# A change to a kernel

A Trainium2 kernel in raw Bass. Each change is traced through the code before it is run; then its result is given, and at the end why.

## The inputs

From the reference program:

~~~python
D_MODEL = 1024
BATCH = 1
SEQ = 256
DEPTH = 1
NSA_HEADS = 8
NSA_KV_GROUPS = 2
NSA_HEAD_DIM = 64
NSA_HEADS_PER_GROUP = NSA_HEADS // NSA_KV_GROUPS
NSA_WIDTH = NSA_HEADS * NSA_HEAD_DIM
NSA_KV_WIDTH = NSA_KV_GROUPS * NSA_HEAD_DIM
CMP_LEN = 32
CMP_STRIDE = 16
SLC_LEN = 64
SLC_TOPN = 16
WINDOW = 512
Q_BLOCK = 128
ROPE_THETA = 500000.0
ROPE_DIM = NSA_HEAD_DIM // 4
HG_HEADS = 4
HG_KEY_DIM = 128
HG_VAL_DIM = 128
HG_WIDTH = HG_HEADS * HG_VAL_DIM
HG_CHUNK = 64
N_GROUPS = 4
EXPERTS_PER_GROUP = 8
N_EXPERTS = N_GROUPS * EXPERTS_PER_GROUP
TOP_K_IN_GROUP = 2
D_FF_EXPERT = 512
RMS_EPS = 1e-6
NEG_INF = -1e30
FORCE_SCORE = 1e4
IN_SPLITS = [NSA_WIDTH, 6 * NSA_KV_WIDTH, 3 * NSA_HEADS,
             HG_HEADS * HG_KEY_DIM, HG_HEADS * HG_KEY_DIM, HG_WIDTH, HG_WIDTH, 2 * D_MODEL]
IN_COLS = sum(IN_SPLITS)
D_MIX = D_MODEL
D_ATTN = D_MIX // 2
D_SSM = D_MIX - D_ATTN
ATTN_HEADS = 4
ATTN_QK_DIM = D_ATTN // (2 * ATTN_HEADS)
ATTN_V_DIM = D_ATTN // ATTN_HEADS
def setup_inputs(seed=0):
    out = dict(first_inputs(seed))
    for name, value in second_inputs(seed + 1).items():
        if name != "x":
            out[name + "_2"] = value
    return out
def setup_inputs(seed=0):
    import zlib
    import numpy as np
    out = dict(_drawn_inputs(seed))
    spreads = {}
    factors = {'attn_norm': 4.212,
     'cmp_pos': 3.187,
     'hg_norm': 3.736,
     'b_grp': 8.0,
     'b_rtr': 7.124,
     'final_norm': 4.387,
     'b_ada_2': 3.291,
     'norm1_g_2': 8.0,
     'lq1_2': 6.937,
     'lk1_2': 5.326,
     'lk2_2': 5.032,
     'subln_g_2': 64.0,
     'ssm_a_re_2': 64.0,
     'ssm_a_im_2': 43.472,
     'ssm_log_dt_2': 47.2,
     'ssm_b_re_2': 58.976,
     'ssm_b_im_2': 64.0,
     'ssm_c_re_2': 54.888,
     'ssm_c_im_2': 53.912,
     'b_glu_2': 177.66,
     'norm2_g_2': 19.895,
     'b_router_2': 49.611,
     'b1_2': 33.774,
     'b2_2': 200.0,
     'final_g_2': 175.103,
     'ffn_norm': 2.928}
    for name, (base, spread) in spreads.items():
        noise = np.random.default_rng([zlib.crc32(name.encode()), seed]).standard_normal(out[name].shape)
        drawn = base * np.exp(spread * noise) if base else spread * noise
        out[name] = jnp.asarray(drawn.astype(out[name].dtype))
    for name, factor in factors.items():
        out[name] = (out[name] * factor).astype(out[name].dtype)
    return out
~~~

## The kernel

This version passes the check below. Parts that the changes do not touch are left out, as marked.

~~~python
import numpy as np
import concourse.bass as bass
from concourse import mybir
from contextlib import ExitStack
F32 = mybir.dt.float32
I32 = mybir.dt.int32
ALU = mybir.AluOpType
ACT = mybir.ActivationFunctionType
AX = mybir.AxisListType
T, D = 256, 1024
NT = T // 128
KC = D // 128
# ... lines 13 to 23 left out
WIDTHS = [("ident", 128), ("ones", 128), ("iota", 64), ("before", 128), ("causal", 128),
# ... lines 25 to 27 left out
          ("lvl", LEVELS * 128), ("tie32", 1024)]
# ... lines 29 to 33 left out
def constants():
# ... lines 35 to 40 left out
    put("ones", np.ones((128, 128)))
# ... lines 42 to 49 left out
    put("lvl", np.stack(lv, 1).reshape(128, -1))
# ... lines 51 to 70 left out
def bass_block_pair(nc, A, out):
    top = ExitStack()
    with top:
        def sbuf(ctx, name, shape, dt=F32):
            return ctx.enter_context(nc.sbuf_tensor(name, shape, dt))
# ... lines 76 to 78 left out
        def S(name):
            if name not in sems:
                sems[name] = cleared.pop() if cleared else top.enter_context(nc.semaphore(name))
            return sems[name]
# ... lines 83 to 90 left out
        CS = sbuf(top, "CS", [128, CO["lvl"][0]])
        ring = sbuf(top, "ring", [128, RING, UNIT])
        X = sbuf(top, "X", [128, NT, D])
        hn = sbuf(top, "hn", [128, NT, KC, 128])
        hT = sbuf(top, "hT", [128, KC, T])
        grow = sbuf(top, "grow", [128, D])
        st = sbuf(top, "st", [128, 8])
        junk = sbuf(top, "junk", [128, D])
        ps = top.enter_context(nc.psum_tensor("ps", [128, 8, 512], F32))
        def K(name, parts=128):
            o, w = CO[name]
            return CS[0:parts, o:o + w]
        ident = K("ident")
        ring_ready = [S(f"ring_ready{j}") for j in range(RING)]
        units_used = S("units_used")
        units = []
        def cols(w, c0, c1):
            return [(w[0].rearrange("(p t) n -> p t n", t=KC)[:, :, c0:c1], KC, c1 - c0)]
        def rows(w, t0, t1, nt):
            n = w.shape[-1]
# ... lines 111 to 133 stand in the diff
        units += rows(A["w_br_nsa"], 0, 4, 4)
        K_OUT = len(units)
        units += rows(A["w_out"], 0, 4, 8) + rows(A["w_out"], 4, 8, 8)
# ... lines 137 to 149 left out
        def load_unit(sp, k):
# ... lines 151 to 159 left out
            elif k >= K_MOE2:
# ... lines 161 to 165 left out
        def unit_arrived(pe, k):
            pe.wait_ge(ring_ready[k % RING], 16 * (k // RING + 1))
        def unit(k):
            n, w = units[k][1:]
            return ring[:, k % RING, 0:n * w].rearrange("p (t n) -> p t n", t=n)
# ... lines 171 to 183 left out
        def chain(eng, name):
            s, n = S(name), chains.setdefault(name, [0])
            def link(ins):
                n[0] += 1
                ins.then_inc(s, 1)
                eng.wait_ge(s, n[0])
            return link
        chains = {}
        class Norm:
            def __init__(self, tag, shift=None):
                self.tag, self.shift = tag, shift
                self.sq, self.sd, self.rt = S(tag + "_squares"), S(tag + "_variance"), S(tag + "_root")
                self.hn, self.tr, self.ev = S(tag + "_normed"), S(tag + "_transposed"), S(tag + "_hT")
# ... lines 197 to 199 left out
            def act(self, a):
                self.act_root(a)
                for t in range(KC):
# ... lines 203 to 206 left out
            def dve_stats(self, v, link):
                for i in range(NT):
                    link(nc.vector.tensor_tensor_reduce(out=junk[:], in0=X[:, i, :], in1=X[:, i, :], scale=1.0,
# ... lines 210 to 214 left out
            def dve(self, v, link):
                self.dve_stats(v, link)
                for i in range(NT):
                    o = hn[:, i].rearrange("q t p -> q p t")
                    x = X[:, i, :].rearrange("q (p t) -> q p t", t=KC)
                    g = grow[:].rearrange("q (p t) -> q p t", t=KC)
                    ins = nc.vector.scalar_tensor_tensor(out=o, in0=x, scalar=st[:, 4 + i:5 + i], in1=g,
                                                         op0=ALU.mult, op1=ALU.mult)
                    if self.shift is not None:
                        link(ins)
                        b = self.shift.rearrange("q (p t) -> q p t", t=KC)
                        ins = nc.vector.tensor_tensor(o, o, b, ALU.add)
                    ins.then_inc(self.hn, 1)
            def pe(self, pe):
                for t in range(KC):
# ... lines 230 to 236 left out
        p1 = ExitStack()
        qkv = sbuf(p1, "qkv", [128, NT, C_HQ])
        hgi = sbuf(p1, "hgi", [128, NT, 512])
        hgg = sbuf(p1, "hgg", [128, NT, 512])
        mrg = sbuf(p1, "mrg", [128, NT, 2 * D])
        hqT = sbuf(p1, "hqT", [128, 4, T])
# ... lines 243 to 249 stand in the diff
        mf = mrg[:].rearrange("p i c -> p (i c)")
        pos2, lbn = mf[0:32, 0:128], mf[0:8, 128:256]
        hnf = hn[:].rearrange("p i t q -> p (i t q)")
# ... lines 253 to 267 left out
        kdup = junk[:].rearrange("p (i a b c) -> p i a b c", i=2, a=4, b=2)
# ... lines 269 to 272 left out
        onsa = junk[:].rearrange("p (i c) -> p i c", i=2)
# ... lines 274 to 280 left out
        osq = hfT[:].rearrange("p (i a) t -> p i (a t)", i=2)
        hst = sm[:, 480:504]
        lb, oml = sm[:, 504:508], sm[:, 508:512]
        ohn = bsum.rearrange("p (i c) -> p i c", i=2)
# ... lines 285 to 291 stand in the diff
            "nsa_roped", "qkT_done", "qkT_kept", "cmp_inT", "cmp_inT_kept", "shortT", "shortT_kept"))
        s_blk, s_cmp, s_kcd, s_kct, s_kctk = (S(n) for n in ("blocks_built", "compressed", "kcmp_roped", "kcmpT_done", "kcmpT_kept"))
        s_sc, s_scs, s_sce, s_pc, s_pct, s_pctk = (S(n) for n in (
            "cmp_scores", "cmp_shifted", "cmp_exp", "cmp_probs", "cmp_probsT", "cmp_probsT_kept"))
# ... lines 296 to 301 stand in the diff
            "hg_out", "hg_squares", "hg_variance", "hg_root", "hg_normed", "hg_gated", "hg_outT", "hg_outT_kept", "hg_bound"))
        b_h, b_hm, b_m, b_mx, b_t, b_tk, b_o, b_x = (S(n) for n in (
            "hg_branch", "hg_branch_gated", "nsa_branch", "mixed", "mixedT", "mixedT_kept", "out_proj", "x1"))
        DEST = [hfT, hqT, (qkv, 0, 512), (qkv, 512, 1024), (qkv, 1024, C_HQ), (hgi, 0, 512), (hgg, 0, 512),
                (mrg, 1024, 1536), (mrg, 1536, 2048), (mrg, 0, 512), (mrg, 512, 1024)]
        STEPS = [(i, ty) for i in range(NT) for ty in range(2)]
        def bc(ap, shape):
            return ap.to_broadcast(shape)
        def follow(steps, order=ORDER):
            for word in order.split():
                name, n = word.rstrip("0123456789"), word.lstrip("ABCDEFGHIJKLMNOPQRSTUVWXYZabcdefghijklmnopqrstuvwxyz")
                if name in steps:
                    steps[name](int(n)) if n else steps[name]()
        def rope(eng, link, t1, t2, cos, sin, shape, tmp):
# ... lines 316 to 318 left out
            kw = dict(zip(names, shape[1:]))
# ... lines 320 to 326 left out
        with nc.Block() as block:
# ... lines 328 to 337 left out
                sp.dma_start(Wc[64:128], A["w_cmp_v"][0].rearrange("(l d) e -> d l e", l=32)).then_inc(s_wc, 16)
                for k in range(5, K_MOE1 + 4):
                    load_unit(sp, k)
            @block.gpsimd
# ... lines 342 to 351 stand in the diff
                    q = qkv[:, i, 0:512].rearrange("p (h d) -> p h d", h=8)
                    link(rope(ng, link, q[:, :, 0:8], q[:, :, 8:16], bc(cos, [128, 8, 8]), bc(sin, [128, 8, 8]), [128, 8, 8], rtmp))
                    for c in (768, 1024):
                        k = qkv[:, i, c:c + 128].rearrange("p (h d) -> p h d", h=2)
                        link(rope(ng, link, k[:, :, 0:8], k[:, :, 8:16], bc(cos, [128, 2, 8]), bc(sin, [128, 2, 8]), [128, 2, 8], rtmp))
                for i in range(NT):
                    for ty in range(2):
                        src = qkv[:, i, 768 + 256 * ty:768 + 256 * ty + 128].rearrange("p (g a d) -> p g a d", g=2, a=1)
                        link(ng.tensor_copy(kdup[:, i, 2 * ty:2 * ty + 2], bc(src, [128, 2, 2, 64])))
# ... lines 361 to 364 left out
            def _(v):
                link = chain(v, "v_chain")
                nv = nc.vector
# ... lines 368 to 373 stand in the diff
                    dv = Dl.rearrange("p (n k) -> p n k", k=2 * half)
                    ref = bc(bv[:, :, half - 1:half], [128, 512 // half, half])
                    nv.tensor_tensor(dv[:, :, half:], bv[:, :, half:], ref, ALU.subtract)
                    nv.tensor_tensor(dv[:, :, 0:half], ref, bv[:, :, 0:half], ALU.subtract).then_inc(h_d, 1)
                def Hpre():
# ... lines 379 to 383 left out
                    v.wait_ge(s_pev, kept("F1"))
# ... lines 385 to 389 left out
                    for h in range(4):
                        ins = nv.tensor_tensor_scan(bsum[:, h * T:h * T + T], bc(K("ones")[:, 0:1], [128, T]), hfT[:, h], 0.0, ALU.mult, ALU.add)
                    link(ins)
                    exponents(0)
                def H(n):
                    if n <= LEVELS:
# ... lines 396 to 400 left out
                        v.wait_ge(s_pev, kept("F3"))
# ... lines 402 to 413 left out
                    m = ident if n == 0 else lvl[:, (n - 1) * 128:n * 128]
                    m = bc(m.rearrange("p (a t) -> p a t", a=1), [128, 4, 128])
# ... lines 416 to 426 left out
                def Ho():
# ... lines 428 to 432 left out
                    for i in range(NT):
                        r = bc(hst[:, 16 + 4 * i:20 + 4 * i].rearrange("p (h n) -> p h n", n=1), [128, 4, 128])
                        o = ohn[:, i].rearrange("p (h c) -> p h c", h=4)
                        nv.tensor_tensor(o, ps[:, i, :].rearrange("p (h c) -> p h c", h=4), r, ALU.mult).then_inc(h_n, 1)
                def Hgate():
# ... lines 438 to 440 left out
                def Nkv():
                    v.wait_ge(s_tvk, 1)
                    v.wait_ge(s_rope, 1)
                    for g in range(2):
                        for a in range(2):
                            src = kvT[:, g, 16 * a:16 * a + 240].rearrange("p (n b) -> p b n", b=16)
                            po = posT[:, 16 * a:16 * a + 16].rearrange("p (b n) -> p b n", n=1)
                            nv.tensor_tensor(blkT[:, 16 * a:16 * a + 16, g, 0:NCMP], src, bc(po, [128, 16, NCMP]),
                                             ALU.add).then_inc(s_blk, 1)
                def Ncmp():
# ... lines 451 to 455 left out
                    link(rope(nv, link, kc[:, 0:8], kc[:, 8:16], K("ccos", 64), K("csin", 64), [64, 8], rtmp))
                    nv.tensor_copy(kcd.rearrange("p (a d) -> p a d", a=2),
                                   bc(kc.rearrange("p (a d) -> p a d", a=1), [64, 2, 64])).then_inc(s_kcd, 1)
                def Nsc():
                    v.wait_ge(s_sc, 1)
                    for i in range(NT):
                        add = K("cadd")[:, i * 16:i * 16 + 16].rearrange("p (a n) -> p a n", a=1)
                        for par in range(2):
                            o = Sc[:, i].rearrange("p (a b) n -> p a b n", b=2)[:, :, par, :]
                            ins = nv.tensor_tensor(o, ps[:, 4 + par, i * 64:i * 64 + 64].rearrange("p (a n) -> p a n", a=4),
                                                   bc(add, [128, 4, 16]), ALU.add)
# ... lines 467 to 470 left out
                    nv.tensor_tensor(S16, S16, bc(mx.rearrange("p (h n) -> p h n", n=1), [128, 16, NCMP]),
# ... lines 472 to 479 left out
                    link(nv.tensor_tensor(S16, S16, bc(su.rearrange("p (h n) -> p h n", n=1), [128, 16, NCMP]), ALU.mult))
                    for i in range(NT):
                        for g in range(2):
                            mul = K("cmul")[:, i * 16:i * 16 + NCMP].rearrange("p (a n) -> p a n", a=1)
                            nv.tensor_tensor(Pc[:, i, :, g, 0:NCMP], Sc[:, i, 4 * g:4 * g + 4, 0:NCMP],
                                             bc(mul, [128, 4, NCMP]), ALU.mult).then_inc(s_pc, 1)
                def M(n):
# ... lines 487 to 493 left out
                    ca = K("causal").rearrange("p (a k) -> p a k", a=1)
                    ins = nv.tensor_tensor(P8[:, :, nk - 128:nk], src[:, :, nk - 128:nk], bc(ca, [128, 8, 128]), ALU.add)
# ... lines 496 to 505 left out
                    nv.tensor_tensor(P8, P8, bc(w8.rearrange("p (h n) -> p h n", n=1), [128, 8, nk]), ALU.mult).then_inc(s_p, 1)
                def Bh(i):
                    v.wait_ge(b_h, i + 1)
                    v.wait_ge(s_gate, 2)
                    nv.tensor_tensor(mrg[:, i, D:], mrg[:, i, D:], ps[:, 6:8, :].rearrange("p b c -> p (b c)"), ALU.mult).then_inc(b_hm, 1)
                def Bn():
                    v.wait_ge(s_gate, 3)
                    v.wait_ge(b_hm, 2)
                    for i in range(NT):
                        v.wait_ge(b_m, i + 1)
                        link(nv.tensor_tensor(mrg[:, i, 0:D], mrg[:, i, 0:D], ps[:, 4 + 2 * i:6 + 2 * i, :].rearrange("p b c -> p (b c)"), ALU.mult))
                        nv.tensor_tensor(mrg[:, i, 0:D], mrg[:, i, 0:D], mrg[:, i, D:2 * D], ALU.add).then_inc(b_mx, 1)
                    v.wait_ge(s_x, 32)
                    for i in range(NT):
# ... lines 520 to 526 stand in the diff
                a.dma_start(grow[:], A["attn_norm"].to_broadcast([128, D])).then_inc(s_grow, 16)
                a.dma_start(cv[:], A["c_2"][0].rearrange("(p t) -> p t", t=KC)).then_inc(s_c, 16)
                a.dma_start(CS[:], A["cst"][:, 0:CO["lvl"][0]]).then_inc(s_cst, 16)
                a.dma_start(lvl[:], A["cst"][:, CO["lvl"][0]:CO["tie32"][0]]).then_inc(s_lvl, 16)
                a.wait_ge(s_c, 16)
# ... lines 532 to 538 stand in the diff
                def F(n):
                    u, h = divmod(n, 2)
                    m = kept(f"F{n}")
                    a.wait_ge(s_proj, m)
# ... lines 543 to 550 left out
                    ins.then_inc(s_pev, 1)
                    if h:
                        a.sem_inc(units_used, 1)
                def Hpre():
# ... lines 555 to 562 left out
                def H(n):
# ... lines 564 to 566 left out
                def Ho():
# ... lines 568 to 573 left out
                def Gate():
                    a.wait_ge(s_pev, kept("F13"))
                    na.activation(qkv[:, :, C_GATE:C_HQ], qkv[:, :, C_GATE:C_HQ], ACT.Sigmoid)
                    na.activation(hgg[:], hgg[:], ACT.Silu).then_inc(s_gate, 1)
                def SigH():
                    a.wait_ge(s_pev, kept("F17"))
                    na.activation(mrg[:, :, D:], mrg[:, :, D:], ACT.Sigmoid).then_inc(s_gate, 1)
                def SigN():
                    a.wait_ge(s_pev, kept("F21"))
                    na.activation(mrg[:, :, 0:D], mrg[:, :, 0:D], ACT.Sigmoid).then_inc(s_gate, 1)
                def Nqk():
# ... lines 585 to 588 left out
                def Nkv():
                    a.wait_ge(s_tv, 1)
                    na.activation(kvT[:], ps[:, 2, :].rearrange("p (a q) -> p a q", a=2), ACT.Copy).then_inc(s_tvk, 1)
                def Nkc():
                    a.wait_ge(s_kct, 1)
                    na.activation(kcT, ps[:, 3, 0:64], ACT.Copy).then_inc(s_kctk, 1)
                def Nsc():
# ... lines 596 to 598 left out
                def Npc():
# ... lines 600 to 602 left out
                def Ht():
# ... lines 604 to 608 left out
                def M(n):
# ... lines 610 to 617 left out
                def Q(n):
# ... lines 619 to 631 left out
                def Nout():
# ... lines 633 to 635 left out
                def Bn():
                    a.wait_ge(b_m, 2)
                    a.dma_start(grow[:], A["ffn_norm"].to_broadcast([128, D])).then_inc(s_grow, 16)
                    for t in range(4):
# ... lines 640 to 663 stand in the diff
                    n0.pe(pe)
                    pe.wait_ge(s_short, 64)
                    nt.transpose(ps[:, 4, 0:32], pos2, K("ident", 32)[:, 0:32])
                    nt.transpose(ps[:, 4, 32:40], lbn, K("ident", 8)[:, 0:8]).then_inc(s_sh, 1)
                    pe.wait_ge(n0.ev, 4)
                def F(n):
# ... lines 670 to 672 left out
                    m = kept(f"F{n}")
                    k = PLACE[f"F{n}"]
                    unit_arrived(pe, k)
                    w = unit(k)
                    width = units[k][2]
                    if m > 2:
                        pe.wait_ge(s_pev, m - 2)
                    if type(DEST[u]) is tuple:
                        for t in range(KC):
                            ins = nt.matmul(ps[:, 6 + m % 2, 0:width], hT[:, t, h * 128:h * 128 + 128],
                                            w[:, t, :], start=t == 0, stop=t == KC - 1)
                    else:
                        for cb in range(2):
                            c = (2 * h + cb) * 128
                            for t in range(KC):
                                ins = nt.matmul(ps[:, 6 + m % 2, cb * 256:cb * 256 + 256], w[:, t, c:c + 128], hT[:, t, :],
                                                start=t == 0, stop=t == KC - 1)
                    ins.then_inc(s_proj, 1)
                def H(n):
                    pe.wait_ge(h_f, 1)
                    pe.wait_ge(s_pev, kept("F3"))
# ... lines 694 to 709 left out
                def Ho():
                    pe.wait_ge(h_am, LEVELS + 2)
                    pe.wait_ge(s_pev, kept("F11"))
# ... lines 713 to 719 left out
                def Ht():
# ... lines 721 to 726 left out
                def Nqk():
# ... lines 728 to 737 left out
                def Nkv():
# ... lines 739 to 743 left out
                def Ncmp():
# ... lines 745 to 753 left out
                def Nkc():
                    pe.wait_ge(s_kcd, 1)
                    nt.transpose(ps[:, 3, 0:64], kcd, K("ident", 64)[:, 0:64]).then_inc(s_kct, 1)
                def Nsc():
# ... lines 758 to 765 left out
                def Npc():
# ... lines 767 to 771 left out
                def M(n):
# ... lines 773 to 784 left out
                    if ty == 0:
                        pe.wait_ge(h_tk, 2)
                        for r in range(4):
                            o = ps[:, i, :].rearrange("p (g r d) -> p g r d", g=2, r=4)[:, :, r, :]
                            nt.matmul(o, PcT[:, i, r, :], vcb.rearrange("p (g d) -> p g d", g=2), start=r == 0, stop=False,
                                      skip_group_check=True)
                def Q(n):
# ... lines 792 to 799 left out
                    for s8 in range(8):
                        h = 2 * (s8 % 4) + s8 // 4
                        for kb in range(i + 1):
                            c = 896 + 256 * ty + (h // 4) * 64
                            ins = nt.matmul(ps[:, i, h * 64:h * 64 + 64], PT[:, kb, s8, :], qkv[:, kb, c:c + 64],
                                            start=False, stop=(ty == 1 and s8 == 7 and kb == i), skip_group_check=True)
                    ins.then_inc(s_pv, 1)
                def Bh(i):
                    unit_arrived(pe, K_BR_HG)
                    pe.wait_ge(s_pev, kept("F21"))
                    if i:
                        pe.wait_ge(b_hm, 1)
                    for h in range(2):
                        for c in range(4):
                            ins = nt.matmul(ps[:, 6 + h, :], ohT[:, c, i * 128:i * 128 + 128], unit(K_BR_HG)[:, c, h * 512:h * 512 + 512],
                                            start=c == 0, stop=c == 3)
                    ins.then_inc(b_h, 1)
# ... lines 817 to 820 left out
                def Nout():
# ... lines 822 to 828 left out
                def Bn():
                    unit_arrived(pe, K_BR_NSA)
                    pe.wait_ge(s_oTk, 2)
                    pe.wait_ge(s_pev, len(FILL))
                    for i in range(NT):
                        if i:
                            pe.wait_ge(b_hm, 2)
                        for h in range(2):
                            for c in range(4):
                                ins = nt.matmul(ps[:, 4 + 2 * i + h, :], onT[:, c, i * 128:i * 128 + 128],
                                                unit(K_BR_NSA)[:, c, h * 512:h * 512 + 512], start=c == 0, stop=c == 3)
                        ins.then_inc(b_m, 1)
                    for t in range(KC):
# ... lines 842 to 849 left out
                    for i in range(NT):
                        for k in range(2):
                            unit_arrived(pe, K_OUT + k)
                            for h in range(2):
                                for c in range(4):
                                    if i == 0 and h == 0:
                                        pe.wait_ge(b_tk, 2 * k + c // 2 + 1)
                                    ins = nt.matmul(ps[:, 4 + 2 * i + h, :], hT[:, 4 * k + c, i * 128:i * 128 + 128],
                                                    unit(K_OUT + k)[:, c, h * 512:h * 512 + 512], start=k == 0 and c == 0,
                                                    stop=k == 1 and c == 3)
# ... lines 860 to 866 stand in the diff
            m = ExitStack()
            nr = 36 if first else 32
            FT = 4 if first else 8
# ... lines 870 to 875 left out
            A0, C0 = 4, 6
            def s(n):
                return S(tag + n)
            wr = sbuf(m, tag + "wr", [128, KC, nr])
# ... lines 880 to 902 left out
            def also(part, eng):
                if part in beside:
                    beside[part](eng)
            with nc.Block() as block:
# ... lines 907 to 916 left out
                def _(a):
                    a.dma_start(wr[:, :, 0:nr - 32], A["w_grp"][0].rearrange("(p t) n -> p t n", t=KC)).then_inc(q_in, 16) if first else None
                    a.dma_start(wr[:, :, nr - 32:nr], A[router][0].rearrange("(p t) n -> p t n", t=KC)).then_inc(q_in, 16)
# ... lines 920 to 936 left out
                def _(v):
# ... lines 938 to 950 left out
                    ins = nv.tensor_tensor(exE.rearrange("p (g n) -> p g n", n=n), lv,
                                           bc(mx.rearrange("p (g n) -> p g n", n=1), [128, G, n]), ALU.subtract)
                    if first:
# ... lines 954 to 956 left out
                        ins = nv.tensor_tensor(exG.rearrange("p (i n) -> p i n", i=NT), lgG,
                                               bc(rs[:, 8:10].rearrange("p (i n) -> p i n", n=1), [128, NT, 4]), ALU.subtract)
                    ins.then_inc(q_ex, 1)
                    def rank(out, l, g, k):
                        b1_ = hTf[:, 0:g * k * k].rearrange("p (g i j) -> p g i j", g=g, i=k)
                        b2_ = hTf[:, 1024:1024 + g * k * k].rearrange("p (g i j) -> p g i j", g=g, i=k)
                        lj = bc(l.rearrange("p g (a j) -> p g a j", a=1), [128, g, k, k])
                        li = bc(l.rearrange("p g (i a) -> p g i a", a=1), [128, g, k, k])
                        tie = bc((tie32 if k == 32 else K(f"tie{k}")).rearrange("p (g i j) -> p g i j", g=1, i=k), [128, g, k, k])
# ... lines 966 to 970 left out
                    if first:
# ... lines 972 to 977 left out
                        link(nv.tensor_tensor(sel[:].rearrange("p i (g n) -> p (i g) n", n=8), rkE.rearrange("p (g n) -> p g n", n=8),
                                              bc(rkG.rearrange("p (g n) -> p g n", n=1), [128, 8, 8]), ALU.mult))
# ... lines 980 to 991 left out
                    nv.tensor_tensor(comb[:], comb[:], bc(rs[:, 4:6].rearrange("p (i n) -> p i n", n=1), [128, NT, 32]),
# ... lines 993 to 1007 left out
                def _(pe):
# ... lines 1009 to 1013 left out
                    for i in range(NT):
                        for t in range(KC):
                            nt.matmul(ps[:, 4, 64 * i:64 * i + nr], hT[:, t, i * 128:i * 128 + 128], wr[:, t, :], start=t == 0, stop=False)
                        ins = nt.matmul(ps[:, 4, 64 * i:64 * i + nr], K("ones", 1), brow[:], start=False, stop=True)
                    ins.then_inc(q_lg, 1)
                    pe.wait_ge(q_sel, 1)
                    nt.matmul(ps[:, 5, 0:32], K("before"), sel[:, 0, :], start=True, stop=True)
                    nt.matmul(ps[:, 5, 32:64], K("before"), sel[:, 1, :], start=True, stop=False)
                    nt.matmul(ps[:, 5, 32:64], K("ones"), sel[:, 0, :], start=False, stop=True)
                    nt.matmul(ps[:, 5, 64:96], K("ones"), sel[:, 0, :], start=True, stop=False)
                    nt.matmul(ps[:, 5, 64:96], K("ones"), sel[:, 1, :], start=False, stop=True).then_inc(q_pos, 1)
# ... lines 1025 to 1037 left out
            xgT = hTf[:, 0:1024].rearrange("p (t c) -> p t c", t=KC)
# ... lines 1039 to 1043 left out
            if not first:
                gm = wf[:, 2048:3072]
                um = junk
                pick = sbuf(m, "pick", [32, 128])
            def rounds(pre, used, ready_value, ready, used_base):
                def z(n):
                    return S(tag + pre + n)
# ... lines 1051 to 1055 left out
                def onehot(v, dst, p2):
                    for i in range(NT):
                        ins = nc.vector.tensor_tensor(dst[:, i, :].rearrange("p (e c) -> p e c", e=E),
                                                      bc(K("iota")[:, 0:cap].rearrange("p (a c) -> p a c", a=1), [128, E, cap]),
                                                      bc(posx[:, i, p2].rearrange("p (e c) -> p e c", c=1), [128, E, cap]), ALU.is_equal)
                    return ins
                def gather(pe):
                    for t in range(KC):
                        for i in range(NT):
                            ins = nc.tensor.matmul(ps[:, A0 + t // 4, (t % 4) * 128:(t % 4) * 128 + 128], hn[:, i, t, :], Pm[:, i, :],
                                                   start=i == 0, stop=i == NT - 1)
                    ins.then_inc(gathered, 1)
                def gather_kept(a):
                    for b in range(2):
                        ins = nc.scalar.activation(xgT[:, 4 * b:4 * b + 4, :].rearrange("p t c -> p (t c)"), ps[:, A0 + b, :], ACT.Copy)
# ... lines 1071 to 1081 left out
                def pe_pair(pe, it, g):
# ... lines 1083 to 1085 left out
                    if not first:
                        pe.wait_ge(pick_ready, g + 1)
                        for b in range(4):
                            nt.matmul(ps[:, b, :], pick[:], b1s[:, 512 * b:512 * b + 512], start=True, stop=False, skip_group_check=True)
                    def arrived(j):
                        pe.wait_ge(ready[(base + j) % RING], ready_value(it, j))
                    for u in range(UP // 2):
                        arrived(2 * u)
                        arrived(2 * u + 1)
                        for t in range(4 if first else 2):
                            for b in range(1 if first else 4):
                                for e in range(E):
                                    w = ring[:, (base + 2 * u + (e // 2 if first else e)) % RING, :]
                                    if first:
                                        c, r = 2048 * (e % 2) + 512 * t, slice(cap * e, cap * e + cap)
                                        ins = nt.matmul(ps[r, u // 2, :], xgT[:, 4 * HALVES[u] + t, r], w[:, c:c + 512], start=u % 2 == 0 and t == 0,
                                                        stop=u % 2 == 1 and t == 3, tile_position=(0, cap * e), skip_group_check=True)
                                    else:
                                        c = 2048 * t + 512 * b
                                        ins = nt.matmul(ps[64 * e:64 * e + 64, b, :], xgT[:, 2 * u + t, 64 * e:64 * e + 64], w[:, c:c + 512],
                                                        start=False, stop=u == 3 and t == 1, skip_group_check=True)
# ... lines 1107 to 1112 left out
                    for i in range(NT):
                        ins = nt.transpose(ps[:, A0, i * 128:i * 128 + 128], Pg[:, i, :], ident)
# ... lines 1115 to 1121 left out
                    for u in range((per_group - UP) // 2):
# ... lines 1123 to 1126 left out
                        for t in range(n):
                            for h in range(2):
                                for e in range(E):
                                    w = ring[:, (base + j + (e // 2 if first else e)) % RING, :]
                                    c, r = 1024 * t + 512 * h + (2048 * (e % 2) if first else 0), slice(cap * e, cap * e + cap)
                                    ins = nt.matmul(ps[r, C0 + h, :], hidT[:, n * u + t, r], w[:, c:c + 512],
                                                    start=u == 0 and t == 0, stop=n * u + t == FT - 1, tile_position=(0, cap * e),
                                                    skip_group_check=True)
# ... lines 1135 to 1138 left out
                    for i in range(NT):
                        for h in range(2):
                            ins = nt.matmul(ps[:, (A0, C0)[i] + h, :], GT[:, i, :], y[:, 512 * h:512 * h + 512], start=True, stop=True)
# ... lines 1142 to 1165 left out
                def dve_pick(v, p2):
                    if not first:
                        nc.vector.tensor_copy(pick[:].rearrange("p (e c) -> p e c", e=2),
                                              bc(K("ident", 32)[:, p2].rearrange("p (e c) -> p e c", c=1), [32, 2, 64])).then_inc(pick_ready, 1)
# ... lines 1170 to 1174 left out
                def dve_pair(v, link, it, g, p):
# ... lines 1176 to 1184 left out
                    for i in range(NT):
                        pv = Pg[:, i, :].rearrange("p (e c) -> p e c", e=E)
                        ins = nv.tensor_tensor(pv, pv, bc(comb[:, i, bass.ds(e_now, E)].rearrange("p (e c) -> p e c", c=1), [128, E, cap]), ALU.mult)
# ... lines 1188 to 1206 left out
                    nv.tensor_copy(GT[:].rearrange("p i c -> p (i c)"), ps[:, A0, 0:256]).then_inc(gt_kept, 1)
                    v.wait_ge(used, up_used(it, per_group))
                    nv.tensor_copy(y[:, 512:1024], ps[:, C0 + 1, :]).then_inc(y_dve, 1)
                    for i, (b, sm_) in enumerate(((A0, acc_a), (C0, acc_c))):
# ... lines 1211 to 1231 left out
            with nc.Block() as block:
# ... lines 1233 to 1280 left out
                def _(v):
# ... lines 1282 to 1286 left out
                    def next_round(r):
                        v.wait_ge(S(tag + "more_added_tile1"), v.snap(r * n_groups + 1))
                        nc.vector.tensor_scalar(posx[:], posx[:], -float(cap), None, ALU.add).then_inc(S(tag + "round_set"), 1)
                        v.wait_ge(S(tag + "round_set"), r + 1)
# ... lines 1291 to 1304 left out
        f_in = S("mod_bias_in")
# ... lines 1306 to 1308 left out
        Bn = sbuf(s5t, "Bn", [128, 2, 16, 16])
# ... lines 1310 to 1314 left out
        f_sv, f_ld, z_vt, z_vtk, z_e, z_ek, z_den, z_rec, z_bc = (S(n) for n in (
            "ssm_vectors_in", "dt_spread", "ssm_vectorsT", "ssm_vectorsT_kept", "lam_ready", "lam_acted", "lam_square", "lam_inverse", "bc_built"))
        def z_loads(sp):
# ... lines 1318 to 1325 left out
            for i, n in enumerate(("ssm_b_re_2", "ssm_b_im_2")):
                sp.dma_start(Bn[:, i], A[n][0].rearrange("(j g) p c -> (g p) j c", j=16)).then_inc(f_sv, 16)
            for i, n in enumerate(("ssm_c_re_2", "ssm_c_im_2")):
                sp.dma_start(Cn[:, i], A[n][0].rearrange("(j g) c p -> (g c) j p", j=4)).then_inc(f_sv, 16)
        def z_pe(pe):
            pe.wait_ge(f_ld, 1)
            nc.tensor.transpose(ps[:, 6, 0:57], SV[:], K("ident", 57)[:, 0:57]).then_inc(z_vt, 1)
# ... lines 1333 to 1344 left out
        def z_gpsimd(g):
# ... lines 1346 to 1348 left out
            ng.tensor_copy(SV[32:48, :].rearrange("j (g p) -> j g p", g=2),
                           bc(ldr[32:48, :].rearrange("j (g p) -> j g p", p=1), [16, 2, 64])).then_inc(f_ld, 1)
# ... lines 1351 to 1370 left out
        def z_tables(g):
# ... lines 1372 to 1386 left out
            zrb = bc(zr_.rearrange("p (j c) -> p j c", c=1), [128, 16, 16])
            zib = bc(zi_.rearrange("p (j c) -> p j c", c=1), [128, 16, 16])
            tmp = junk[:, 0:512].rearrange("p (k j c) -> p k j c", k=2, j=16)
            for k, (x, y_, op) in enumerate(((0, 1, ALU.subtract), (1, 0, ALU.add))):
                ng.tensor_tensor(tmp[:, 0], Bn[:, x], zrb, ALU.mult)
                link(ng.tensor_tensor(tmp[:, 1], Bn[:, y_], zib, ALU.mult))
                link(ng.tensor_tensor(tmp[:, 0], tmp[:, 0], tmp[:, 1], op))
                ng.tensor_scalar(Bp[:, k, :, 0, :], tmp[:, 0], K("even"), None, ALU.mult)
                link(ng.tensor_scalar(Bp[:, k, :, 1, :], tmp[:, 0], K("odd"), None, ALU.mult))
            for k in range(2):
                ng.tensor_scalar(Cp[:, k, :, 0:64], Cn[:, k], K("geven"), None, ALU.mult)
                link(ng.tensor_scalar(Cp[:, k, :, 64:128], Cn[:, k], K("godd"), None, ALU.mult))
            for j8 in (slice(0, 8), slice(8, 16)):
                def col(ap, n):
                    return bc(ap.rearrange("p (j n) -> p j n", n=1), [128, 8, n])
# ... lines 1402 to 1406 left out
                while n < T:
                    a_r, a_i = Wp[:, 0, j8, 0:n], Wp[:, 1, j8, 0:n]
                    o_r, o_i = Wp[:, 0, j8, n:2 * n], Wp[:, 1, j8, n:2 * n]
                    u_ = [b[:, 0:8 * n].rearrange("p (j t) -> p j t", j=8) for b in (junk, grow)]
# ... lines 1411 to 1431 left out
        m, _ = mixture("m1_", K_MOE1, moe1_src, moe1_dst, "w_rtr", "b_rtr", 2, True, n1, after1, True,
                       dict(router_sync=z_loads, router_pe=z_pe, router_act=z_act, router_act_end=z_act_end, router_gpsimd=z_gpsimd,
# ... lines 1434 to 1448 left out
                ins = nc.tensor.matmul(ps[:, g, 0:128 * w], K("ones")[32 * g:32 * g + 1, :],
                                       modrow[32 * g:32 * g + 1, 6 * half + j0:6 * half + j0 + w, :].rearrange("p j c -> p (j c)"),
                                       start=True, stop=True, tile_position=(32 * g, 0))
# ... lines 1452 to 1535 left out
        with nc.Block() as block:
# ... lines 1537 to 1541 left out
            def _(pe):
# ... lines 1543 to 1579 left out
                def C(q):
# ... lines 1581 to 1585 left out
                    for n, (k, x) in enumerate(((0, terms[0]), (1, terms[1]), (0, terms[2]), (1, terms[3]))):
                        for jj in range(4):
                            ins = nt.matmul(ps[32 * jj:32 * jj + 32, 4, 0:256], CT[:, k, q, 32 * jj:32 * jj + 32],
                                            x[:, jj * 256:jj * 256 + 256], start=n == 0, stop=n == 3, tile_position=(0, 32 * jj),
                                            skip_group_check=True)
# ... lines 1591 to 1722 left out
            def _(v):
# ... lines 1724 to 1744 left out
                def H(q):
# ... lines 1746 to 1859 left out
~~~

## The check

Each version is built for the chip and then run in the instruction-level simulator with its race detector on. The run must end, and the outputs must be finite and agree with the reference within bounds. A version can fail by a data race, a semaphore race, a deadlock, NaN or inf, wrong values, a read of memory that it has not written, or a refusal by the build. The simulator fills memory that was never written with NaN and refuses most reads of bytes that still belong to an earlier tile.

## Change 1, to the kernel above

~~~diff
--- before.py
+++ after.py
@@ -111,23 +111,25 @@
             return [(w[0].rearrange("(t p) n -> p t n", t=nt)[:, t0:t1, :], t1 - t0, n)]
         SECT = [(C_HF, C_HI), (C_HQ, C_HF), (0, 512), (512, 1024), (1024, C_HQ), (C_HI, C_HG), (C_HG, C_MRG)] + \
                [(C_MRG + 512 * j, C_MRG + 512 * (j + 1)) for j in (2, 3, 0, 1)]
-        ORDER = "A0 A1 F0 F1 Hpre F2 F3 H0 F4 H1 F5 H2 F6 H3 F7 H4 F8 H5 F9 H6 Nrope F10 H7 F11 H8 Nqk F12 Ho Nkv F13 A2 Gate Hgate " \
-                "Ncmp Ht F14 Nkc F15 Nsc A3 F16 Npc M0 F17 SigH Q0 A4 M1 F18 Q1 M2 F19 A5 Q2 A6 M3 F20 F21 Bh0 SigN Q3 Bh1 A7 Nout A8 A9 A10 A11 Bn"
-        FILL = [w for w in ORDER.split() if w[0] in "FA" and w[1].isdigit()]
+        ORDER = "F0 A0 A1 F1 B0 B1 A2 Hpre F2 B2 F3 H0 F4 H1 F5 H2 F6 A3 H3 F7 H4 B3 F8 A4 H5 F9 H6 B4 Nrope F10 A5 H7 F11 H8 B5 Nqk " \
+                "F12 Ho Nkv A6 F13 Gate Hgate B6 Ncmp Ht F14 A7 Nkc F15 Nsc B7 F16 Npc M0 A8 F17 SigH Q0 B8 M1 F18 A9 Q1 M2 F19 B9 " \
+                "Q2 M3 F20 A10 A11 F21 B10 B11 Bh0 SigN Q3 Bh1 Nout Bn"
+        FILL = [w for w in ORDER.split() if w[0] in "FB" and w[1].isdigit()]
+        TURNS = [w.replace("A", "B") for w in ORDER.split() if w == "Bh0" or w[1].isdigit() and (w[0] == "A" or w[0] == "F" and int(w[1:]) % 2 == 0)]
         PLACE = {}
-        for w in ORDER.split():
+        for w in TURNS:
             if w == "Bh0":
                 K_BR_HG = len(units)
                 units += rows(A["w_br_hg"], 0, 4, 4)
-            elif w not in FILL:
-                continue
-            elif w[0] == "A":
+            elif w[0] == "B":
                 PLACE[w] = len(units)
                 units += cols(A["w_ada_2"], 512 * int(w[1:]), 512 * (int(w[1:]) + 1))
-            elif int(w[1:]) % 2 == 0:
+            else:
                 PLACE[w] = PLACE[f"F{int(w[1:]) + 1}"] = len(units)
                 c0, c1 = SECT[int(w[1:]) // 2]
                 units += cols(A["w_in"], c0, c1)
+        given = [PLACE[w] for w in FILL if w[0] == "B" or int(w[1:]) % 2]
+        assert given == sorted(given)
         def kept(w):
             return FILL.index(w) + 1
         K_BR_NSA = len(units)
@@ -243,7 +245,7 @@
         hfT = sbuf(p1, "hfT", [128, 4, T])
         lvl = sbuf(p1, "lvl", [128, LEVELS * 128])
         cv = sbuf(p1, "cv", [128, KC])
-        cwide = sbuf(p1, "cwide", [128, KC, 32])
+        part = sbuf(p1, "part", [128, 512])
         hgn = sbuf(p1, "hgn", [128, 1])
         W1 = sbuf(p1, "W1", [128, 5888])
         Xf = X[:].rearrange("p i c -> p (i c)")
@@ -285,7 +287,7 @@
         ohT = kk.rearrange("p (a q) -> p a q", a=4)
         n0 = Norm("n0")
         s_short, s_lvl = S("short_vectors_in"), S("level_masks_in")
-        s_c, s_ca, s_cw = S("cond_in"), S("cond_activated"), S("cond_wide")
+        s_c, s_ca, s_cw = S("cond_in"), S("cond_activated"), S("modulation_partial")
         s_cst, s_x, s_grow, s_wc = S("consts_in"), S("x_in"), S("gain_in"), S("cmp_weights_in")
         s_proj, s_pev, s_gate = S("proj_done"), S("proj_kept"), S("gates_ready")
         s_rope, s_tq, s_tqk, s_tv, s_tvk, s_sh, s_shk = (S(n) for n in (
@@ -296,6 +298,10 @@
         s_s, s_mx, s_exp, s_p, s_pt, s_ptk, s_pv = (S(n) for n in (
             "scores", "scores_max", "scores_exp", "probs", "probsT", "probsT_kept", "pv_done"))
         s_o, s_oT, s_oTk = S("nsa_out_kept"), S("nsa_outT"), S("nsa_outT_kept")
+        def partial(j):
+            if j < 5:
+                return junk[:, 512 * (j % 2):512 * (j % 2) + 512]
+            return part[:] if j % 2 else lvl[:, 0:512]
         h_f, h_ln, h_d, h_e, h_qk, h_a, h_am = (S(n) for n in (
             "forget", "log_forget", "level_exponents", "level_factors", "level_operands", "level_products", "level_added"))
         h_o, h_sq, h_v, h_r, h_n, h_g, h_t, h_tk, h_lb = (S(n) for n in (
@@ -342,10 +348,9 @@
             def _(g):
                 link = chain(g, "g_chain")
                 ng = nc.gpsimd
-                g.wait_ge(s_ca, 1)
-                ng.tensor_copy(cwide[:], bc(cv[:].rearrange("p (t c) -> p t c", c=1), [128, KC, 32])).then_inc(s_cw, 1)
                 g.wait_ge(s_cst, 16)
                 g.wait_ge(s_pev, kept("F9"))
+                g.wait_ge(s_proj, kept("B4"))
                 for i in range(NT):
                     cos = K("cos")[:, i * 8:i * 8 + 8].rearrange("p (a c) -> p a c", a=1)
                     sin = K("sin")[:, i * 8:i * 8 + 8].rearrange("p (a c) -> p a c", a=1)
@@ -368,6 +373,21 @@
                 v.wait_ge(s_x, 16)
                 v.wait_ge(s_grow, 16)
                 n0.dve(v, link)
+                def Ada(j):
+                    v.wait_ge(s_ca, 1)
+                    k, out_ = PLACE[f"B{j}"], partial(j)
+                    w = unit(k)
+                    unit_arrived(v, k)
+                    if j >= 2:
+                        v.wait_ge(s_proj, kept(f"B{j - 2}"))
+                    for t in range(KC):
+                        if t == 0:
+                            ins = nv.tensor_scalar(out_, w[:, t, :], cv[:, t:t + 1], None, ALU.mult)
+                        else:
+                            ins = nv.scalar_tensor_tensor(out=out_, in0=w[:, t, :], scalar=cv[:, t:t + 1], in1=out_, op0=ALU.mult, op1=ALU.add)
+                        if t < KC - 1:
+                            link(ins)
+                    ins.then_inc(s_cw, 1)
                 def exponents(L):
                     half = 1 << L
                     bv = bsum.rearrange("p (n k) -> p n k", k=2 * half)
@@ -520,7 +540,7 @@
                         v.wait_ge(b_o, i + 1)
                         nv.tensor_tensor(X[:, i, :], X[:, i, :], ps[:, 4 + 2 * i:6 + 2 * i, :].rearrange("p b c -> p (b c)"),
                                          ALU.add).then_inc(b_x, 1)
-                follow(dict(Hpre=Hpre, H=H, Ho=Ho, Hgate=Hgate, Nkv=Nkv, Ncmp=Ncmp, Nsc=Nsc, M=M, Bh=Bh, Bn=Bn))
+                follow(dict(A=Ada, Hpre=Hpre, H=H, Ho=Ho, Hgate=Hgate, Nkv=Nkv, Ncmp=Ncmp, Nsc=Nsc, M=M, Bh=Bh, Bn=Bn))
             @block.scalar
             def _(a):
                 na = nc.scalar
@@ -532,7 +552,7 @@
                 na.activation(cv[:], cv[:], ACT.Silu).then_inc(s_ca, 1)
                 n0.act(a)
                 def Ada(j):
-                    m = kept(f"A{j}")
+                    m = kept(f"B{j}")
                     a.wait_ge(s_proj, m)
                     na.activation(modrow[:, j, :], ps[:, 6 + m % 2, 0:128], ACT.Copy).then_inc(s_pev, 1)
                     a.sem_inc(units_used, 1)
@@ -640,24 +660,20 @@
                         a.wait_ge(b_t, t + 1)
                         na.activation(hT[:, 2 * t:2 * t + 2, :].rearrange("p t q -> p (t q)"), ps[:, t, :],
                                       ACT.Copy).then_inc(b_tk, 1)
-                follow(dict(F=F, A=Ada, Hpre=Hpre, H=H, Ho=Ho, Gate=Gate, SigH=SigH, SigN=SigN, Nqk=Nqk, Nkv=Nkv, Nkc=Nkc, Nsc=Nsc,
+                follow(dict(F=F, B=Ada, Hpre=Hpre, H=H, Ho=Ho, Gate=Gate, SigH=SigH, SigN=SigN, Nqk=Nqk, Nkv=Nkv, Nkc=Nkc, Nsc=Nsc,
                             Npc=Npc, Ht=Ht, M=M, Q=Q, Nout=Nout, Bn=Bn))
             @block.tensor
             def _(pe):
                 nt = nc.tensor
                 def Ada(j):
-                    m = kept(f"A{j}")
-                    unit_arrived(pe, PLACE[f"A{j}"])
-                    pe.wait_ge(s_cw, 1)
-                    if m > kept("F21"):
-                        pe.wait_ge(b_hm, 2)
+                    m = kept(f"B{j}")
+                    pe.wait_ge(s_cst, 16)
+                    pe.wait_ge(s_cw, j + 1)
                     if m > 2:
                         pe.wait_ge(s_pev, m - 2)
-                    w = unit(PLACE[f"A{j}"])
-                    for t in range(KC):
-                        for g in range(4):
-                            ins = nt.matmul(ps[32 * g:32 * g + 32, 6 + m % 2, 0:128], cwide[:, t, :], w[:, t, 128 * g:128 * g + 128],
-                                            start=t == 0, stop=t == KC - 1, tile_position=(0, 32 * g), skip_group_check=True)
+                    for g in range(4):
+                        ins = nt.matmul(ps[32 * g:32 * g + 32, 6 + m % 2, 0:128], K("ones")[:, 0:32], partial(j)[:, 128 * g:128 * g + 128],
+                                        start=True, stop=True, tile_position=(0, 32 * g), skip_group_check=True)
                     ins.then_inc(s_proj, 1)
                 def norm():
                     pe.wait_ge(s_cst, 16)
@@ -860,7 +876,7 @@
                         ins.then_inc(b_o, 1)
                     pe.wait_ge(b_o, 2)
                     pe.sem_inc(units_used, 2)
-                follow(dict(F=F, A=Ada, H=H, Ho=Ho, Ht=Ht, Nqk=Nqk, Nkv=Nkv, Ncmp=Ncmp, Nkc=Nkc, Nsc=Nsc, Npc=Npc, M=M, Q=Q,
+                follow(dict(F=F, B=Ada, H=H, Ho=Ho, Ht=Ht, Nqk=Nqk, Nkv=Nkv, Ncmp=Ncmp, Nkc=Nkc, Nsc=Nsc, Npc=Npc, M=M, Q=Q,
                             Bh=Bh, Nout=Nout, Bn=Bn))
         p1.close()
         def mixture(tag, base, w_src, w_dst, router, bias, topk, first, norm, after, acc_in_x, beside={}):
~~~

### Trace

1. Hunks in order.
   - ORDER now has vector turns A0..A11 and PE/ACT turns B0..B11; FILL, TURNS and PLACE are rebuilt, with an assert.
   - `cwide` [128,8,32] becomes `part` [128,512].
   - `s_cw` is renamed.
   - `partial(j)` maps to junk halves for j<5, then to `part` (odd j) or `lvl[:, 0:512]` (even j).
   - GpSimd loses the cwide copy and gains a wait on `s_proj`.
   - Vector gains `Ada`, and its follow dict gains A.
   - ACT `Ada` is keyed to B.
   - PE `Ada` becomes four ones-matmuls per j, on banks 6+m%2. It drops `unit_arrived` and the `b_hm` wait.
   - The follow dicts are renamed.

2. Unit order: does the assert hold? TURNS by hand: F0 B0 B1 B2 F2 F4 F6 B3 F8 B4 F10 B5 F12 B6 F14 B7 F16 B8 F18 B9 F20 B10 B11 Bh0. The places are F0=0, B0=1, B1=2, B2=3, F2=4, ... B3=7, F8=8, ... F20=20, B10=21, B11=22, Bh=23. FILL order of the freeing words is F1(0) B0(1) B1(2) B2(3) F3(4) F5(5) F7(6) B3(7) ... F21(20) B10(21) B11(22). This is sorted, so ACT's `units_used` increments free units in load order. `"Bh0"` fails `w[1].isdigit()`, so it stays out of FILL, and `follow` parses it as name "Bh", not "B".

3. FILL numbering: 22 F words and 12 B words make 34. The last entries are F20=31, F21=32, B10=33, B11=34.

4. New operands. `tensor_scalar` and `scalar_tensor_tensor` take a [P,1] SBUF scalar `cv[:, t:t+1]`, and all operands start at partition 0. The chain on `out_` is linked for t=0..6 and the eighth instruction raises `s_cw`; no read of the running sum is left unordered. The ones matmul sums `partial` over 128 partitions into 32 rows of each column tile, which equals the former product with a widened cv. `cv` is read after `s_ca` reaches 1. `K("ones")` is read after `s_cst` reaches 16.

5. Junk reuse: can a partial be overwritten while PE reads it? j=2 waits `s_proj` >= kept("B0"), j=3 waits B1, j=4 waits B2. The first three vector turns come after `n0.dve` on the same engine, whose junk writes go through `link`. GpSimd's `kdup` writes to junk follow `g.wait_ge(s_proj, kept("B4"))`; B3 precedes B4 on PE, and matmuls complete in program order, as the Trainium skill's TensorE page states. B4 itself waits for `s_cw` 5, so all five vector writes are covered. Closed.

6. `part` and `lvl`: j=5 writes `part` for the first time; j=7 waits B5, j=9 waits B7, j=11 waits B9. For `lvl`, j=6 comes after H8 on the vector, and H8 is the last numbered H word, so the printed mask read `lvl[:, (n - 1) * 128:n * 128]` is earlier on that engine, and each multiply that reads it goes through `link`, so the vector has waited for it. j=8 waits B6, j=10 waits B8. The space grows by 1 KiB per partition; the total cannot be formed from the printed lines.

7. Deadlock: does any wait point forward in ORDER? A_j stands before B_j everywhere, for example A3 between F6 and H3 with B3 after H4, and A10 A11 between F20 and F21 with B10 B11 after F21. A_j waits on B_{j-2}, which is earlier. The PE's B_j waits `s_cw` j+1 from an earlier vector turn. The ring slots needed by A11 (unit 22) depend on a unit at least one ring length earlier; for any RING of 4 or more that is F19 or earlier, issued before A11's turn. GpSimd's B4 wait precedes Nrope. No cycle appears. RING's value is left out, but step 2 shows load order matches freeing order.

8. Removed waits on PE. `unit_arrived` is replaced by the vector's arrival wait, which `s_cw` carries. The removed line `if m > kept("F21"): pe.wait_ge(b_hm, 2)` guarded A turns that came after Bh0 and Bh1 on banks 6 and 7. All B turns now precede Bh0, so that direction needs no guard.

9. The opposite direction: who protects B10 and B11 in banks 6 and 7 from Bh0? B10 has m=33 and writes bank 6+33%2 = 7. B11 has m=34 and writes bank 6. ACT evacuates each with `na.activation(modrow[:, j, :], ps[:, 6 + m % 2, 0:128], ACT.Copy).then_inc(s_pev, 1)`, after `s_proj` reaches 33 and 34, raising `s_pev` to 33 and 34.

10. Bh0 on PE, printed in full: `unit_arrived(pe, K_BR_HG)`, then `pe.wait_ge(s_pev, kept("F21"))`, that is `s_pev` >= 32, and no `b_hm` wait because i is 0. It then writes `ps[:, 6 + h, :]`, bank 6 first and bank 7 second, with start at c==0. In the old ORDER "F20 F21 Bh0" made F21 the last filler before Bh0, so that value covered both banks. Now two fillers stand between.

11. Does another wait cover it? PE's B11 waits `s_pev` >= m-2 = 32, which is the same value. `unit_arrived` for unit 23 needs the slot of unit 23-RING to be free; with several slots that says nothing about units 21 and 22. The `s_cw` waits come from the vector, which runs ahead of ACT here. The next PE wait on `s_pev` that covers all fillers is `pe.wait_ge(s_pev, len(FILL))` in Bn, after both Bh turns. So once `s_pev` is 32, PE issues B10, B11 and Bh0 in a row; Bh0's first matmul writes bank 6 while ACT's read of B11 from bank 6 has no order with it, and the same holds for bank 7 and B10.

12. The access is a PE write and an ACT read on the same bank and all four quadrants. The Trainium skill's PSUM page calls such an overlap a collision with wrong reads, and asks for a semaphore guard by bank. Here the two also overlap in bytes, columns 0:128.

13. Weighing: spaces, operands, unit order and the SBUF partials close on printed lines. The unordered pair of step 11 exists on every schedule, since no chain links ACT's last two copies to Bh0. Wrong modulation rows could follow from it, but the race detector should report the pair first. The forecast is a data race on PSUM banks 6 and 7 between ACT's B10/B11 copies and Bh0's matmuls.

Verdict before the run: it fails with a data race (chance of passing: 4 in 100).

### Result

The version failed with a data race.

~~~text
PsumBankConflict: PSUM bank conflict (core 0): PE WRITE(ps) and the earlier Activation READ(ps) both use PSUM bank 7, partitions 0-31, and nothing orders them: the earlier instruction is Activation instruction #108 and engine PE is only synchronized with Activation instructions through #107.
Prior Instruction I-928 : ACT Activation wait:S[proj_done]>=33 out=[dt.float32@modrow_set+1280:[[1536, 128], [1, 128]]] in=[dt.float32@ps_set+3584:[[4096, 128], [1, 128]], 0, 1, 0] func=ActivationFunctionType.Copy  update:S[proj_kept]++1
Current Instruction I-1713 :  PE Matmult out=[dt.float32@ps_set+3584:[[4096, 128], [1, 512]]] in=[dt.float32@ring_set+20992:[[24576, 128], [1, 512]], dt.float32@W1_set:[[5888, 128], [1, 128]]] start_tensor_calc=True stop_tensor_calc=False tile_size=(128, 128) tile_position=(0, 0) 
~~~

## Trying a fix

Steps 9 to 11 found this fault. I-928, Activation #108, waits `proj_done` >= 33 and is B10's copy from bank 7. I-1713 is Bh0's matmul with h=1. Its `s_pev` wait at 32 reaches F21, hence only #107; it must reach B11's 34.

~~~diff
--- before.py
+++ after.py
@@ -823,5 +823,5 @@
                 def Bh(i):
                     unit_arrived(pe, K_BR_HG)
-                    pe.wait_ge(s_pev, kept("F21"))
+                    pe.wait_ge(s_pev, kept("B11"))
                     if i:
                         pe.wait_ge(b_hm, 1)
~~~

`kept("B11")` is 34, so Bh0 starts after both copies and banks 6 and 7 are free. ACT runs B10 and B11 before SigN in its queue, and neither copy needs anything from Bh0, so no cycle arises. Counts and space stay as they are. What remains is a fault that this one hid, in a left-out line that relied on the old order around Nout or on junk; the printed waits suggest none. Chance of passing: 88 in 100.

The patched version passed the check.

The run confirms that a wait for 34 in `Bh` orders both copies before `Bh0`, and the check found no second fault behind this one; the patched version was not run on a chip. The patch cures the fault: `Bh0` first writes bank 6, which B11's copy reads, so 34 is the least count that covers it. It gives up only the unsafe overlap of `Bh0` with those copies. `Bh1` meets the same wait already satisfied.

## Why change 1 failed

The rule is the PSUM page's guard by bank: a TensorE write at the same time as a ScalarE read in one bank and quadrant raises an error and can spoil the read. The columns overlap too, so a chip could also lose modulation values (not run). Before the change F21 was the last filler ahead of `Bh0`, with count 29, so the same line covered every earlier copy, and the later A turns had the `b_hm` guard.

The trace in hindsight. The forecast was right. Steps 9 to 11 decided it.

One loose spot is step 11: "once `s_pev` is 32, PE issues B10, B11 and Bh0 in a row". B10's own wait is 33-2 = 31, so B10 can go before 32; of the three, only B11 and `Bh0` need 32. Its clause that the vector "runs ahead of ACT here" is a guess, not needed for the finding.

Step 7 left RING open; the message's ring width 24576 at 4096 per unit gives 6, within its "4 or more". Step 13 says that the spaces close on printed lines, but step 6 could not form the total from them. Steps 5 to 7 rested partly on left-out lines; the patched version was built and passed in the simulator, which met no fault there.

To carry over. When turns that share alternating PSUM banks are reordered, recompute each later wait that names a particular turn (here `kept("F21")`) and check that it still covers the last evacuation of each bank before the next writer.
